# A change to a kernel

A Trainium2 kernel in Tile. Each change is traced through the code before it is run; then its result is given, and at the end why.

## The inputs

From the reference program:

~~~python
D_MODEL = 2048
BATCH = 1
SEQ = 128
DEPTH = 1
DEC_BATCH = 1
DEC_SEQ = 512
PAST_LEN = 128
GRID_W = 64
MIX_W = D_MODEL
GROUP_W = MIX_W // 4
POOL_WINDOWS = (2, 4, 8, 16)
POOL_CH = GROUP_W // len(POOL_WINDOWS)
LRU_W = GROUP_W
LRU_BLOCKS = 8
LRU_BLOCK_W = LRU_W // LRU_BLOCKS
LRU_CONV = 4
LRU_C = 8.0
CM_W = GROUP_W
CM_CONV = 31
NA_HEADS = 8
NA_HEAD_DIM = GROUP_W // NA_HEADS
NA_KH = 8
NA_KW = 16
Q_BLOCK = 128
D_FF = ((8 * D_MODEL // 3 + 255) // 256) * 256
N_MOD = 6
P_POOL = 0
P_LRU_X = P_POOL + GROUP_W
P_LRU_G = P_LRU_X + LRU_W
P_CM = P_LRU_G + LRU_W
P_QKV = P_CM + 2 * CM_W
D_IN = P_QKV + 3 * GROUP_W
EPS = 1e-6
NEG_INF = -1e30
kernel_name = 'hybrid_pool_lru_conv_natten_prefix_step'
~~~

The reference program's inputs, by name, type and shape:

~~~text
x_prompt: float32 [1, 128, 2048]
x_sample: float32 [1, 512, 2048]
cache_k: float32 [1, 1, 128, 8, 64]
cache_v: float32 [1, 1, 128, 8, 64]
state_lru: float32 [1, 1, 2, 512]
c: float32 [1, 2048]
c_ctx: float32 [2048]
w_ada: float32 [1, 2048, 12288]
b_ada: float32 [1, 12288]
g_pre_mix: float32 [1, 2048]
g_post_mix: float32 [1, 2048]
g_pre_ffn: float32 [1, 2048]
g_post_ffn: float32 [1, 2048]
w_in: float32 [1, 2048, 4096]
pool_w: float32 [1, 4, 128, 128]
pool_scale: float32 [1, 512]
lru_conv_w: float32 [1, 4, 512]
lru_conv_b: float32 [1, 512]
lru_gate_w: float32 [1, 2, 2, 8, 64, 64]
lru_gate_b: float32 [1, 2, 2, 512]
lru_lambda: float32 [1, 2, 512]
cm_dw_w: float32 [1, 31, 512]
cm_dw_b: float32 [1, 512]
cm_ln_g: float32 [1, 512]
cm_ln_b: float32 [1, 512]
cm_pw_w: float32 [1, 512, 512]
cm_pw_b: float32 [1, 512]
na_rpb: float32 [1, 8, 15, 31]
w_out: float32 [1, 2048, 2048]
ffn_w1: float32 [1, 2048, 5632]
ffn_w3: float32 [1, 2048, 5632]
ffn_w2: float32 [1, 5632, 2048]
~~~

## The kernel

This version passes the check below. Parts that the changes do not touch are left out, as marked.

~~~python
from contextlib import ExitStack
import concourse.bass as bass
import concourse.tile as tile
from concourse import mybir
from concourse._compat import with_exitstack
F32 = mybir.dt.float32
F32R = mybir.dt.float32r
AF = mybir.ActivationFunctionType
ALU = mybir.AluOpType
AX = mybir.AxisListType
P = 128
D = 2048
TP = 128
TS = 512
T = TP + TS
NT = T // P
# ... lines 17 to 24 stand in the diff
WINDOWS = (2, 4, 8, 16)
SEQS = ((0, TP), (TP, TS))
V_GPM, V_GPF, V_PS, V_LCW, V_LCB, V_LGB, V_LAM, V_H0 = 0, 16, 32, 36, 52, 56, 72, 80
V_DWW, V_DWB, V_LNG, V_LNB, V_PWB, V_BADA = 88, 212, 216, 220, 224, 228
NV = 228 + 96
def f32(ap):
    return ap.bitcast(F32)
class Stream:
    def __init__(self, nc, pools, part_pools):
        self.nc, self.pools, self.part_pools = nc, pools, part_pools
        self.items, self.pieces = [], []
        self.loaded = self.cut = self.at = 0
        self.ahead = 0
        self.out = {k: 0 for k in pools}
        self.part_out = [0] * len(part_pools)
        self.raw, self.parts = {}, {}
    def add(self, src, dims, split, where="raw"):
        j = len(self.items)
        self.items.append((src, dims, split, where))
        self.pieces += [(j, 0), (j, 1)] if split else [(j, None)]
# ... lines 45 to 57 left out
    def load(self):
        while self.loaded < len(self.items):
            src, dims, split, where = self.items[self.loaded]
            pool, most = self.pools[where]
            if self.out[where] >= most:
                return
            t = pool().tile([P, 1024], F32, tag="raw", name=f"raw{self.loaded}")
            self.nc.sync.dma_start(out=self.view(t, dims), in_=src)
            self.raw[self.loaded] = t
            self.out[where] += 1
            self.loaded += 1
    def cut_ahead(self, upto):
        while self.cut <= upto and self.cut < len(self.pieces):
            j, half = self.pieces[self.cut]
            if j >= self.loaded:
                return
            src, dims, split, where = self.items[j]
            if split:
# ... lines 76 to 82 left out
                hi = pool.tile([P, 512], F32R, tag="hi", name=f"hi{self.cut}")
                lo = pool.tile([P, 512], F32R, tag="lo", name=f"lo{self.cut}")
# ... lines 85 to 92 left out
    def take(self, hold=0):
        i = self.at
        for j in [j for j in self.parts if j < i - hold]:
            self.part_out[self.parts.pop(j)[2]] -= 1
        for j in [j for j in self.raw if not self.items[j][2] and j < self.pieces[i][0]]:
            self.raw.pop(j)
            self.out[self.items[j][3]] -= 1
        self.load()
        self.cut_ahead(i)
        self.load()
        self.cut_ahead(i + self.ahead)
        self.load()
        self.at += 1
        j, half = self.pieces[i]
        src, dims, split, where = self.items[j]
        if split:
            hi, lo, _ = self.parts[i]
            d = (dims[0] // 2,) + tuple(dims[1:])
            return self.view(hi, d), self.view(lo, d)
        return self.view(self.raw[j], dims)
@with_exitstack
def backbone(ctx: ExitStack, tc: tile.TileContext, a, outs):
    nc = tc.nc
# ... lines 116 to 126 stand in the diff
        return ps.tile([P, 512], F32, tag="b", name=name)
    def mm(out, lhsT, rhs, start, stop):
        nc.tensor.matmul(out=out, lhsT=lhsT, rhs=rhs, start=start, stop=stop)
    vec = const.tile([P, NV], F32, name="vec")
# ... lines 131 to 134 left out
    cs = const.tile([P, KD, 32], F32, name="cs")
    S1 = const.tile([P, KD, 2], F32, name="S1")
    H1 = const.tile([P, KD, 2], F32, name="H1")
    S2 = const.tile([P, KD, 2], F32, name="S2")
    H2 = const.tile([P, KD, 2], F32, name="H2")
    gm1 = const.tile([P, 512], F32, name="gm1")
    gm2 = const.tile([P, 512], F32, name="gm2")
# ... lines 142 to 151 stand in the diff
    pools = {}
    def scope(name, bufs=1, **kw):
        c = ExitStack()
        return c.enter_context(tc.tile_pool(name=name, bufs=bufs, **kw)), c
    def small(name):
        return smallp.tile([P, 1], F32, tag="r", name=name, bufs=12)
# ... lines 158 to 166 left out
    def rsqrt(r, v, t):
        for _ in rsqrt_steps(r, v, t):
            pass
    def token_sum(b, src, first, last):
        for t in range(NT):
            mm(b[:, t:t + 1], src[:, t * P:(t + 1) * P], ones, first, last)
    def spread(v, name):
        bs = [bank(name + "a"), bank(name + "b")]
        for t in range(NT):
            b, c = (bs[0], t) if t < 3 else (bs[1], t - 3)
            mm(b[:, c * P:(c + 1) * P], v[:, t:t + 1].to_broadcast([P, P]), ident, True, True)
        return bs
# ... lines 179 to 184 stand in the diff
            self.key = key
        def __gt__(self, n):
            return more[self.key] > n
    st = Stream(nc, {"raw": (lambda: rawp, 4), "ada": (lambda: pools["ada"], 5)},
                [(lambda: partp, 4), (lambda: pools["part"], Count("n"))])
    w_in, w_out, w1, w3, w2 = a["w_in"], a["w_out"], a["w1"], a["w3"], a["w2"]
# ... lines 191 to 197 stand in the diff
    for i in range(4):
        order += [("lx", i, 4 + i), ("lg", i, 8 + i)]
    for i in range(4):
        order += [("q", i, 20 + i), ("k", i, 24 + i), ("v", i, 28 + i)]
# ... lines 202 to 204 left out
    TAPS, WAIT, WAIT2 = 3, 3, 3
    N_KEPT = 8
    first_order = [order[n][2] for n in range(31, -1, -1)]
    def step(items, emit):
        for it in items:
            st.add(*it)
        return emit
    def add(pairs):
        return [step(items, emit) for items, emit in pairs]
    def merge(main, side, upto=None):
        upto = upto or len(main)
        out, j = [], 0
        for i, m in enumerate(main):
            out.append(m)
            e = min(len(side), (len(side) * (i + 1) + upto - 1) // upto)
            out += side[j:e]
            j = e
        return out + side[j:]
    fillers = []
    def advance(n=1):
        for _ in range(n):
            for f in list(fillers):
                try:
                    next(f)
                except StopIteration:
                    fillers.remove(f)
# ... lines 231 to 233 left out
    acc_bank = {}
    def ada_steps(m0, sub, dS, dH, vg, then=None):
        def one(k):
            def emit():
                g = st.take()
                if k == 0:
                    acc_bank[m0, sub] = bank(f"ada{m0}_{sub}")
                b = acc_bank[m0, sub]
                for j in range(4):
                    mm(b[32 * j:32 * j + 32, 0:256], cs[:, k, :],
                       g[:, j // 2, 256 * (j % 2):256 * (j % 2) + 256], k == 0, k == KD - 1)
                if k == KD - 1:
                    fillers.append(ada_end(m0, sub, dS, dH, vg, then))
            return [ada_item(m0, sub, k)], emit
        return [one(k) for k in range(KD)]
    def ada_end(m0, sub, dS, dH, vg, then):
        b = acc_bank.pop((m0, sub))
        t = rowp.tile([P, 512], F32, tag="row", name=f"am{m0}_{sub}")
        (nc.vector.tensor_copy if m0 == 0 else nc.scalar.copy)(t[:, 0:256], b[:, 0:256])
        yield
        pt = bank(f"at{m0}_{sub}")
# ... lines 255 to 257 left out
        ks = slice(4 * sub, 4 * sub + 4)
        for m, q0, dst in ((m0, 0, dH), (m0 + 1, 2, dS)):
            bias = vec[:, V_BADA + 16 * m + 4 * sub:V_BADA + 16 * m + 4 * sub + 4].rearrange(
                "p (j b o) -> p j b o", b=2, o=1)
            nc.vector.tensor_tensor(
                out=dst[:, ks, :].rearrange("p (j b) c -> p j b c", b=2),
                in0=pv[:, q0:q0 + 2, :, 0:2], in1=bias.to_broadcast([P, 2, 2, 2]), op=ALU.add)
# ... lines 265 to 267 left out
            in1=vec[:, vg + 4 * sub:vg + 4 * sub + 4].rearrange("p (k o) -> p k o", o=1).to_broadcast([P, 4, 2]),
            op=ALU.mult)
        if then is not None:
# ... lines 271 to 304 stand in the diff
    def gemm_b(b0, b1, hi, lo, ks, first, last):
        for kk, k in enumerate(ks):
            s0, s1 = first and kk == 0, last and kk == len(ks) - 1
            for w, r, x, y in ((hi, Rh, s0, False), (hi, Rl, False, False), (lo, Rh, False, s1)):
                if b0 is not None:
                    mm(b0[:, 0:XA], w[:, kk, :], r[k][:, 0:XA], x, y)
                if b1 is not None:
                    mm(b1[:, 0:T - XA], w[:, kk, :], r[k][:, XA:T], x, y)
    def sb(name):
        return pools["s"].tile([P, T], F32, tag="s", name=name)
# ... lines 315 to 320 left out
    def first_step(i):
        fs = first_order[2 * i:2 * i + 2]
        def emit(e):
            hi, lo = st.take()
            f = fs[e]
            b0, b1 = bank(f"w{f}a"), bank(f"w{f}b")
            gemm_b(b0, b1, hi[:, 0], lo[:, 0], range(KC0), True, True)
            t = sb(f"u{f}")
            nc.scalar.copy(t[:, 0:XA], b0[:, 0:XA])
            nc.scalar.copy(t[:, XA:T], b1[:, 0:T - XA])
            if 2 * i + e < 32 - N_KEPT:
                nc.gpsimd.dma_start(out=ud[f], in_=t)
            else:
                parts[f] = t
            advance()
        src = a["w_in"][i * 2:i * 2 + 2, :, 0:KC0, :].rearrange("f p k c -> p f k c")
# ... lines 337 to 340 left out
    def last_step(n):
        kind, i, f = order[n]
        def emit(g):
# ... lines 344 to 346 left out
            b0, b1 = acc_bank["w"]
            k0 = KC0 + 6 * g
            hi, lo = st.take()
            gemm_b(b0, b1, hi, lo, range(k0, k0 + 3), g == 0, False)
            advance()
            hi, lo = st.take()
# ... lines 353 to 390 left out
    def attention():
# ... lines 392 to 396 left out
        def pre(hp):
# ... lines 398 to 408 left out
            for t in range(4):
                c0, n = cols(t)
# ... lines 411 to 421 left out
            for t in range(4):
                c0, n = cols(t)
# ... lines 424 to 428 left out
            for t in range(4):
                c0, n = cols(t)
# ... lines 431 to 438 left out
        def score(hp, t):
# ... lines 440 to 442 left out
            for e in range(2):
# ... lines 444 to 446 left out
                else:
                    c0, n = cols(t)
# ... lines 449 to 455 left out
            if t == 4:
# ... lines 457 to 461 left out
                for b, pr, s4 in both:
                    nc.scalar.activation(out=pr[:, 0:P], in_=b[:, 0:P], func=AF.Exp, scale=0.125,
                                         bias=s4[:, 0:1], accum_out=s4[:, 1:2])
# ... lines 465 to 586 left out
                cm["sum"] = sb("cmsum")
            if i:
                nc.gpsimd.tensor_tensor(out=cm["sum"], in0=cm["sum"] if i > 1 else cm[0], in1=o, op=ALU.add)
# ... lines 590 to 628 left out
        for _ in range(2):
# ... lines 630 to 677 left out
    def lru():
# ... lines 679 to 705 left out
        def scan(d, i):
            a_, b_, m_ = ri.pop((i, 0)), ri.pop((i, 1)), ms_.pop(i)
# ... lines 708 to 725 left out
        for i in range(4):
# ... lines 727 to 733 left out
            for j, d in ((0, -2), (1, -1), (3, 1)):
                for s0, n in SEQS:
                    lo_, hi_ = max(0, -d), min(n, n - d)
# ... lines 737 to 797 left out
    xt = []
# ... lines 799 to 804 left out
        xt[k] = None
    def h_make(k):
        t = xt[k]
        for cond, s in ((0, slice(0, TP)), (1, slice(TP, T))):
# ... lines 809 to 832 left out
    wbank, mix, gbank = {}, {}, {}
    def wout_step(n, gi, ts):
        y0, kg = kgroups[gi]
        def emit():
            if gi == 0:
                for t in ts:
                    wbank[t] = bank(f"wo{n}_{t}")
            if gi == 5 and 0 in ts:
                gbank["G"] = pools["x"].tile([P, 512], F32, tag="g0", name=f"g0_{n}")
                gate_rows(0, 0, gbank["G"], slice(n * 512, n * 512 + 512))
            for kk in range(2):
                hi, lo = st.take()
                k = y0 + kk
                s0, s1 = gi == 0 and kk == 0, gi == 7 and kk == 1
                for t in ts:
                    tt = slice(t * P, (t + 1) * P)
                    mm(wbank[t], Rh[k][:, tt], hi[:, 0, :], s0, False)
                    mm(wbank[t], Rh[k][:, tt], lo[:, 0, :], False, False)
                    mm(wbank[t], Rl[k][:, tt], hi[:, 0, :], False, s1)
                    if s1:
                        b = wbank.pop(t)
                        cc = slice(n * 512, n * 512 + 512)
                        if t not in mix:
                            mix[t] = pools["x"].tile([P, D], F32, tag="mix", name=f"mix{t}", bufs=5)
                        jk = pools["x"].tile([P, 512], F32, tag="tm", name=f"jk{n}_{t}", bufs=3)
                        nc.scalar.activation(out=jk, in_=b, func=AF.Square, accum_out=ssq[:, t, n:n + 1])
                        g = gbank.pop("G") if t == 0 else gbank[1][:, cc]
                        nc.vector.tensor_tensor(out=mix[t][:, cc], in0=b, in1=g, op=ALU.mult)
                advance()
        return [(w_out[kg, n], (2, 512), True)], emit
    p_wo = [add([wout_step(0, gi, range(NT)) for gi in range(8)])]
# ... lines 864 to 906 stand in the diff
            b = wbank.pop(t)
            cc = slice(n * 512, n * 512 + 512)
            if c == 0:
                if t not in acc:
                    acc[t] = pools["x"].tile([P, D], F32, tag="acc", name=f"acc{t}", bufs=5)
                nc.scalar.copy(acc[t][:, cc], b)
            else:
                nc.vector.tensor_tensor(out=acc[t][:, cc], in0=b, in1=acc[t][:, cc], op=ALU.add)
            if last:
                jk = pools["x"].tile([P, 512], F32, tag="jk", name=f"jf{n}_{t}")
                nc.scalar.activation(out=jk, in_=acc[t][:, cc], func=AF.Square, accum_out=ssq[:, t, n:n + 1])
                g = G2[:, 0 if t == 0 else 1, cc]
                if n < 2:
                    (nc.gpsimd if n else nc.vector).tensor_tensor(out=acc[t][:, cc], in0=acc[t][:, cc], in1=g, op=ALU.mult)
                else:
                    gated[t, n] = tailp.tile([P, 512], F32, tag="gt", name=f"gt{n}_{t}", bufs=4)
                    (nc.gpsimd if n == 2 else nc.vector).tensor_tensor(out=gated[t, n], in0=acc[t][:, cc], in1=g, op=ALU.mult)
                if n == 3:
# ... lines 925 to 946 stand in the diff
                for t in range(NT):
                    for i in range(8):
                        if i % 4 == 0:
                            wbank[t] = bank(f"f2l_{i}_{t}")
# ... lines 951 to 957 stand in the diff
        nc.vector.tensor_scalar(out=e, in0=e, scalar1=1.0 / D, scalar2=EPS, op0=ALU.mult, op1=ALU.add)
        nc.vector.tensor_scalar(out=v, in0=ssq[:, t, 3:4], scalar1=1.0 / D, scalar2=e,
                                op0=ALU.mult, op1=ALU.add)
        rsqrt(rs, v, w)
        for n in (2, 3, 0, 1):
            cc = slice(n * 512, n * 512 + 512)
            o = acc[t][:, cc]
            if n == 0 or (n == 1 and t < NT - 1):
                nc.scalar.activation(out=o, in_=o, func=AF.Copy, scale=rs)
                nc.gpsimd.tensor_tensor(out=o, in0=o, in1=x2s[t][:, cc], op=ALU.add)
            else:
                nc.vector.scalar_tensor_tensor(out=o, in0=gated.pop((t, n)) if n >= 2 else o, scalar=rs,
                                               in1=x2s[t][:, cc], op0=ALU.mult, op1=ALU.add)
            if n % 2:
                cw = slice((n - 1) * 512, (n + 1) * 512)
                nc.sync.dma_start(out=y_all[t * P:(t + 1) * P, cw], in_=acc[t][:, cw])
    def rms_scale(t, n, name, at=0):
        v, r, w = small("v" + name), small("r" + name), small("w" + name)
        nc.vector.tensor_reduce(out=v, in_=ssq[:, t, at:at + n], axis=AX.X, op=ALU.add)
        nc.vector.tensor_scalar(out=v, in0=v, scalar1=1.0 / D, scalar2=EPS, op0=ALU.mult, op1=ALU.add)
        rsqrt(r, v, w)
# ... lines 979 to 1000 stand in the diff
    def decay():
        lam = vec[:, V_LAM:V_LAM + 8]
        z, s_, q_, p_, m_ = (sm[:, i, :] for i in range(5))
# ... lines 1004 to 1006 left out
        nc.scalar.activation(out=z, in_=z, func=AF.Exp, scale=-1.0)
        nc.vector.tensor_scalar(out=s_, in0=z, scalar1=2.0, scalar2=None, op0=ALU.add)
        yield
        nc.vector.reciprocal(out=s_, in_=s_)
        nc.vector.tensor_tensor(out=s_, in0=s_, in1=z, op=ALU.mult)
        yield
        nc.vector.tensor_tensor(out=q_, in0=s_, in1=s_, op=ALU.mult)
        nc.vector.tensor_scalar(out=p_, in0=q_, scalar1=1.0 / 17, scalar2=1.0 / 15, op0=ALU.mult, op1=ALU.add)
        yield
        for n in (13, 11, 9, 7, 5, 3, 1):
            nc.vector.tensor_tensor(out=p_, in0=p_, in1=q_, op=ALU.mult)
# ... lines 1018 to 1049 left out
    st.ahead = 12
# ... lines 1051 to 1053 left out
    ada_ctx.close()
    fillers += [mixers()]
    pool_f = pooling()
    for e, main in zip(p_c1, is_main):
        e()
        if main:
            advance()
            if ready.get(("v", 3)) and pool_f not in fillers and not ready.get("pool"):
                fillers.append(pool_f)
                ready["pool"] = True
    ready["w_in"] = True
    for i in range(4):
        put_f32(Y_LRU + i, y_lru.pop(i))
    run(p_wo[0][0:4])
    drain()
    for i in range(4):
        put_f32(Y_ATT + i, y_att.pop(i))
    s_ctx.close()
    pools["x"], x_ctx = scope("xp")
    pools["part"], part_ctx = scope("partx", 4)
    more["n"] = 4
    G = pools["x"].tile([P, D], F32, tag="G", name="G")
    gate_rows(0, 1, G)
    gbank[1] = G
    run(p_wo[0][4:])
    run(p_wo[1])
    dgs, x_next = {}, {}
    def x_load(t, n):
        if t < NT:
            x = pools["x"].tile([P, 512], F32, tag="xt", name=f"xm{t}_{n}", bufs=4)
            nc.gpsimd.dma_start(out=x, in_=a["x"][t * P:(t + 1) * P, n * 512:(n + 1) * 512])
            x_next[t, n] = x
    def chain_a(t):
        xp = pools["x"]
        rs = rms_scale(t, 4, f"m{t}")
        for n in range(4):
            cc = slice(n * 512, n * 512 + 512)
            nc.vector.scalar_tensor_tensor(out=mix[t][:, cc], in0=mix[t][:, cc], scalar=rs, in1=x_next.pop((t, n)),
                                           op0=ALU.mult, op1=ALU.add)
            x_load(t + 1, n)
            if n == 1:
                yield
        nc.gpsimd.dma_start(out=x2d[t], in_=mix[t])
        for n in range(4):
            cc = slice(n * 512, n * 512 + 512)
            jk = xp.tile([P, 512], F32, tag="tm", name=f"jm{n}_{t}", bufs=3)
            nc.scalar.activation(out=jk, in_=mix[t][:, cc], func=AF.Square, accum_out=ssq[:, t, 4 + n:5 + n])
        yield
        r2 = rms_scale(t, 4, f"n{t}", 4)
        dg = xp.tile([P, P], F32, tag="dg", name=f"dg{t}", bufs=2)
        nc.vector.tensor_scalar(out=dg, in0=ident, scalar1=r2, scalar2=None, op0=ALU.mult)
        dgs[t] = dg
        yield
    def chain_b(t):
        cond = 0 if t == 0 else 1
        xp = pools["x"]
        dg = dgs.pop(t)
        tt = slice(t * P, (t + 1) * P)
        for kq in range(4):
            b = bank(f"tp{t}_{kq}")
# ... lines 1114 to 1158 stand in the diff
        gate_rows(1, cond, G2[:, cond, :])
    x2s = []
    for t in range(NT):
        x = tailp.tile([P, D], F32, name=f"x2_{t}")
        nc.gpsimd.dma_start(out=x, in_=x2d[t])
# ... lines 1164 to 1174 stand in the diff
    + [x + i for i in range(3, -1, -1) for x in (8, 4)] + [x + i for i in range(3, -1, -1) for x in (16, 12)]
)
_CONST = {}
def _constants():
    import numpy as np
    if not _CONST:
        m = np.full((8, 16, 3, 32), -1e30, np.float32)
        for ty, t in enumerate((0, 1, 3)):
            for cl in range(16):
                s = min(max(16 * t + cl - 8, 0), 48) - (16 * t - 8)
                m[:, cl, ty, s:s + 16] = 0.0
        _CONST["cst"] = np.concatenate([np.eye(128, dtype=np.float32), m.reshape(128, 96)], axis=1)
        inv = np.zeros((4, 640), np.float32)
        for g, w in enumerate(WINDOWS):
            for s0, n in SEQS:
                pos = np.arange(n)
                lo, hi = np.clip(pos - w // 2, 0, n), np.clip(pos - w // 2 + w, 0, n)
                inv[g, s0:s0 + n] = 1.0 / (hi - lo)
        _CONST["inv"] = inv
    return _CONST
def _layout(x):
    import numpy as np
    A = {k: np.asarray(v) for k, v in x.items()}
    fm = lambda v, n: np.moveaxis(v.reshape(v.shape[:-1] + (n, 128)), -1, 0).reshape(128, -1)
    o = {}
    xa = np.concatenate([A["x_prompt"][0], A["x_sample"][0]], axis=0)
    o["x"] = xa
    o["xT"] = xa.T.reshape(16, 128, 640)
# ... lines 1203 to 1214 stand in the diff
    o["pw_w"] = A["cm_pw_w"][0]
    o["pool_w"] = A["pool_w"][0]
    gw = A["lru_gate_w"][0].reshape(4, 4, 2, 64, 64)
    bd = np.zeros((4, 4, 2, 64, 2, 64), np.float32)
    for e in range(2):
        bd[:, :, e, :, e, :] = gw[:, :, e]
    o["gate_w"] = bd.reshape(16, 128, 128).transpose(1, 0, 2)
    wide = np.zeros((8, 15, 48), np.float32)
    wide[:, :, 8:39] = A["na_rpb"][0]
    rp = np.stack([wide[:, :, 15 - cl:47 - cl] for cl in range(16)]).reshape(16, 8, 480)
    o["rpb"] = np.stack([rp[:, :, (7 - r) * 32:(7 - r) * 32 + 256] for r in range(8)]).reshape(128, 8, 256)
    ba = A["b_ada"][0]
    rows = np.zeros((2, 2, 128, 512), np.float32)
    for i, (m, g) in enumerate(((2, "g_post_mix"), (5, "g_post_ffn"))):
        rows[i, 0] = np.repeat(ba[m * 2048:(m + 1) * 2048].reshape(4, 512), 32, axis=0)
        rows[i, 1] = np.repeat(A[g][0].reshape(4, 512), 32, axis=0)
    o["rows"] = rows
# ... lines 1232 to 1241 left out
def kernel(**inputs):
# ... lines 1243 to 1252 left out
    for i, shape in enumerate(((T, D), (TP, 512), (TP, 512), (2, 512))):
        outs.append(nc.dram_tensor(f"out_{i}_dram", shape, F32, kind="ExternalOutput").ap())
# ... lines 1255 to 1260 left out
~~~

## The check

Each version is built for the chip and then run in the instruction-level simulator with its race detector on. The run must end, and the outputs must be finite and agree with the reference within bounds. A version can fail by a data race, a semaphore race, a deadlock, NaN or inf, wrong values, a read of memory that it has not written, or a refusal by the build. The simulator fills memory that was never written with NaN and refuses most reads of bytes that still belong to an earlier tile. Tile gives a tile its slot at its first write; tiles of one tag take their slots in the order in which the code first writes them, while other ready work may be reordered; a deadlock over slots is found when the kernel is built.

## Change 1, to the kernel above

~~~diff
--- before.py
+++ after.py
@@ -17,8 +17,10 @@
 KD = D // P
 KH = 4
 NFF = 44
-CF = 4
-NC = NFF // CF
+TH = T // 2
+KP = KD // 2
+CHUNKS = (8, 8, 8, 8, 8, 4)
+NC = len(CHUNKS)
 XA = 384
 EPS = 1e-6
 GW = 64
@@ -116,11 +118,14 @@
     y_all, o_k, o_v, o_st = outs
     pool = lambda name, bufs=1, **kw: ctx.enter_context(tc.tile_pool(name=name, bufs=bufs, **kw))
     const = pool("const")
-    rawp = pool("rawp", 4)
-    partp = pool("partp", 4)
-    rowp = pool("rowp", 2)
-    rctx = ExitStack()
-    resid = rctx.enter_context(tc.tile_pool(name="resid", bufs=1, side="right"))
+    smallp = pool("smallp")
+    wctx = ExitStack()
+    rawp = wctx.enter_context(tc.tile_pool(name="rawp", bufs=4))
+    partp = wctx.enter_context(tc.tile_pool(name="partp", bufs=4))
+    rowp = wctx.enter_context(tc.tile_pool(name="rowp", bufs=2))
+    rhctx, rlctx = ExitStack(), ExitStack()
+    rhp = rhctx.enter_context(tc.tile_pool(name="rhp", bufs=1, side="right"))
+    rlp = rlctx.enter_context(tc.tile_pool(name="rlp", bufs=1, side="right"))
     ps = pool("ps", 8, space=bass.MemoryType.PSUM)
     dram = pool("dram", 1, space=bass.MemoryType.DRAM)
     def bank(name):
@@ -142,10 +147,9 @@
     lc = const.tile([P, 2, 8], F32, name="lc")
     sm = const.tile([P, 8, 8], F32, name="sm")
     ssq = const.tile([P, NT, 8], F32, name="ssq")
-    smallp = pool("smallp")
     mask = cst[:, P:P + 96].rearrange("p (t j) -> p t j", t=3)
-    RhG = [resid.tile([P, 4, T], F32R, name=f"RhG{k}") for k in range(KD // 4)]
-    RlG = [resid.tile([P, 4, T], F32R, name=f"RlG{k}") for k in range(KD // 4)]
+    RhG = [rhp.tile([P, 4, T], F32R, name=f"RhG{k}") for k in range(KD // 4)]
+    RlG = [rlp.tile([P, 4, T], F32R, name=f"RlG{k}") for k in range(KD // 4)]
     Rh = [RhG[k // 4][:, k % 4, :] for k in range(KD)]
     Rl = [RlG[k // 4][:, k % 4, :] for k in range(KD)]
     HALF = (slice(0, XA), slice(XA, T))
@@ -179,6 +183,7 @@
     ud = dram.tile([32, P, T], F32, name="ud")
     x2d = dram.tile([NT, P, D], F32, name="x2d")
     gd = dram.tile([2, 2, D], F32, name="gd")
+    ggd = dram.tile([NFF // 2, P, 2, T], F32, name="ggd")
     more = {"n": 0}
     class Count:
         def __init__(self, key):
@@ -191,7 +196,7 @@
     def ada_item(m0, sub, k):
         return (a["w_mod"][m0 // 3, sub, k], (2, 512), False, "ada" if m0 == 0 else "raw")
     def gate_item(m, half, k):
-        return (a["w_gate"][m // 3, half, k], (1024,), False)
+        return (a["w_gate"][m // 3, half, k], (4, 256), False)
     order = []
     for i in range(4):
         order += [("ca", i, 12 + i), ("cg", i, 16 + i)]
@@ -271,34 +276,32 @@
             for k in range(4 * sub, 4 * sub + 4):
                 then(k)
                 yield
-    def gate_steps(m, dst, row, burst=KD):
+    def gate_steps(m, dst, row):
         def one(k, half):
+            cc = slice(half * 256, half * 256 + 256)
             def emit():
-                if k % burst == 0 and half == 0:
-                    acc_bank[m] = bank(f"gate{m}_{k}")
-                if k == (KD - 4 if burst == KD else 0) and half == 0:
-                    rws = [rowp.tile([P, 512], F32, tag="row", name=f"row{m}_{i}") for i in range(2)]
+                if k == 0:
+                    acc_bank[m] = bank(f"gate{m}_{half}")
+                if k == KD - 4:
+                    rws = [rowp.tile([P, 512], F32, tag="row", name=f"row{m}_{half}_{i}") for i in range(2)]
                     for i in range(2):
-                        nc.gpsimd.dma_start(out=rws[i], in_=a["rows"][row, i])
+                        nc.gpsimd.dma_start(out=rws[i][:, cc], in_=a["rows"][row, i, :, cc])
                     acc_bank[m, "rows"] = rws
                 b = acc_bank[m]
                 g = st.take()
-                for j in range(2):
-                    q = 2 * half + j
-                    mm(b[32 * q:32 * q + 32, :], cs[:, k, :], g[:, 512 * j:512 * j + 512],
-                       k % burst == 0, k % burst == burst - 1)
-                if k % burst == burst - 1 and half == 1:
+                for q in range(4):
+                    mm(b[32 * q:32 * q + 32, 0:256], cs[:, k, :], g[:, q, :], k == 0, k == KD - 1)
+                if k == KD - 1:
                     b = acc_bank.pop(m)
-                    rws = acc_bank[m, "rows"]
-                    nc.vector.tensor_tensor(out=dst, in0=b, in1=rws[0] if k < burst else dst, op=ALU.add)
-                    if k == KD - 1:
-                        nc.vector.tensor_tensor(out=dst, in0=dst, in1=rws[1], op=ALU.mult)
-                        acc_bank.pop((m, "rows"))
+                    rws = acc_bank.pop((m, "rows"))
+                    nc.vector.tensor_tensor(out=dst[:, cc], in0=b[:, 0:256], in1=rws[0][:, cc], op=ALU.add)
+                    nc.vector.tensor_tensor(out=dst[:, cc], in0=dst[:, cc], in1=rws[1][:, cc], op=ALU.mult)
+                    if half:
                         for cond in range(2):
                             nc.gpsimd.dma_start(out=gd[row, cond].rearrange("(q x) -> q x", q=4),
                                                 in_=dst[cond:P:32, :])
             return [gate_item(m, half, k)], emit
-        return [one(k, half) for k in range(KD) for half in range(2)]
+        return [one(k, half) for half in range(2) for k in range(KD)]
     u = {}
     parts = {}
     ready = {}
@@ -864,43 +867,163 @@
     p_wo.append(add([wout_step(1, gi, range(NT)) for gi in range(8)]))
     for ts in ((0, 1, 2), (3, 4)):
         p_wo.append(add([wout_step(n, gi, ts) for n in (2, 3) for gi in range(8)]))
-    gh, gl, acc, hb, late, gated = {}, {}, {}, {}, [], {}
-    def ff1_step(f, which, kh, part="XY"):
-        wsrc = w1 if which == 0 else w3
-        def emit():
-            key = f, which
-            if kh == 0:
-                b = hb.get(key, [None, None])
-                for i, p_ in enumerate("XY"):
-                    if p_ in part:
-                        b[i] = bank(f"h{which}_{f}{p_}")
-                hb[key] = b
-            b0, b1 = hb[key]
-            for h in range(2):
-                hi, lo = st.take()
-                k0 = kh * 8 + h * 4
-                gemm_b(b0 if "X" in part else None, b1 if "Y" in part else None, hi, lo,
-                       range(k0, k0 + 4), k0 == 0, k0 == 12)
-                advance(1)
-            if kh == 1 and "Y" in part:
-                hb.pop(key)
-                fp = pools["x"]
-                if which == 0:
-                    s = fp.tile([P, T], F32, tag="si", name=f"si{f}", bufs=2)
-                    nc.scalar.activation(out=s[:, 0:XA], in_=b0[:, 0:XA], func=AF.Silu)
-                    nc.scalar.activation(out=s[:, XA:T], in_=b1[:, 0:T - XA], func=AF.Silu)
-                    hb["s"] = s
-                else:
-                    s = hb["s"]
-                    nc.vector.tensor_tensor(out=s[:, 0:XA], in0=b0[:, 0:XA], in1=s[:, 0:XA], op=ALU.mult)
-                    nc.vector.tensor_tensor(out=s[:, XA:T], in0=b1[:, 0:T - XA], in1=s[:, XA:T], op=ALU.mult)
-                    gh[f] = fp.tile([P, T], F32R, tag="gh", name=f"gh{f}", bufs=6)
-                    gl[f] = fp.tile([P, T], F32R, tag="gl", name=f"gl{f}", bufs=6)
-                    nc.scalar.copy(gh[f], s)
-                    nc.vector.tensor_tensor(out=gl[f], in0=s, in1=f32(gh[f]), op=ALU.subtract)
-        return [(wsrc[f, :, kh * 8:kh * 8 + 8, :], (8, P), True)], emit
+    NP = 7
+    TOKENS = (((0, 0), (1, 1), ALU.add), ((0, 1), (1, 1), ALU.subtract), ((0, 0), None, None),
+              ((1, 0), (0, 0), ALU.subtract), ((0, 0), (0, 1), ALU.add), ((1, 1), None, None),
+              ((1, 0), (1, 1), ALU.add))
+    WEIGHTS = (((0, 0), (1, 1), ALU.add, False), ((1, 0), (1, 1), ALU.add, False), ((0, 1), (1, 1), ALU.subtract, False),
+               ((0, 1), (0, 0), ALU.add, True), ((1, 1), None, None, True), ((1, 0), (0, 0), ALU.subtract, True),
+               ((0, 0), None, None, True))
+    BLOCKS = ((0, 0), (1, 1), (1, 0), (0, 1))
+    ch, cl, hal = [None] * NP, [None] * NP, [None, None]
+    units = [(p, wh) for p in range(NFF // 2) for wh in range(2)]
+    raw, half, held, cs_, bk = {}, {}, {}, {}, {}
+    N_W, N_HI = 5, 3
+    room = {"w": 0, "hi": 0, "plain": 0, "most": 2, "extra": []}
+    at = {"load": 0}
+    def slot(name, dt=F32, tag="w", own=False):
+        if dt == F32 and room["extra"] and not own:
+            return room["extra"].pop(0), "extra"
+        most = N_W if tag == "w" else N_HI
+        if room[tag] >= most or (dt == F32 and room["plain"] >= room["most"]):
+            return None
+        room[tag] += 1
+        room["plain"] += dt == F32
+        return pools["w"].tile([P, KP, P], dt, tag=tag, name=name, bufs=most), ("plain" if dt == F32 else tag)
+    def give(got):
+        if got[1] == "extra":
+            room["extra"].append(got[0])
+        elif got[1] == "plain":
+            room["plain"] -= 1
+            room["w"] -= 1
+        else:
+            room[got[1]] -= 1
+    def load_weights(upto=None):
+        while at["load"] < min(4 * len(units), upto or 9999):
+            if upto is None and len(room["extra"]) + min(room["most"] - room["plain"], N_W - room["w"]) < 2:
+                return
+            u_, b_ = divmod(at["load"], 4)
+            p, wh = units[u_]
+            kf = BLOCKS[b_]
+            got = slot(f"B{kf[0] + 1}{kf[1] + 1}_{wh}_{p}", own=upto is not None and kf[1] == 0)
+            assert got is not None, "no room for a block"
+            nc.sync.dma_start(out=got[0], in_=(w1 if wh == 0 else w3)[p, kf[0], kf[1]])
+            raw[u_, kf] = got
+            at["load"] += 1
+    def weight_sum(s):
+        u_, i = divmod(s, NP)
+        x, y, op, last = WEIGHTS[i]
+        for kf in (x, y):
+            if kf is not None and (u_, kf) not in raw:
+                load_weights()
+                assert (u_, kf) in raw, ("no room for a block", s, room, list(raw))
+        bx = raw[u_, x]
+        t = bx
+        if y is not None:
+            if not last:
+                t = slot(f"t{i}_{u_}")
+                assert t is not None, "no room for a sum"
+            nc.vector.tensor_tensor(out=t[0], in0=bx[0], in1=raw[u_, y][0], op=op)
+        if last:
+            raw.pop((u_, x))
+        hi = slot(f"hi{i}_{u_}", F32R, "hi")
+        nc.scalar.copy(hi[0], t[0])
+        half[s] = (t, hi)
+    def weight_low(s):
+        t, hi = half.pop(s)
+        u_, i = divmod(s, NP)
+        lo = slot(f"lo{i}_{u_}", F32R)
+        assert lo is not None, "no room for a part"
+        nc.vector.tensor_tensor(out=lo[0], in0=t[0], in1=f32(hi[0]), op=ALU.subtract)
+        give(t)
+        held[s] = (hi, lo)
+    def product(s):
+        u_, i = divmod(s, NP)
+        hi, lo = held.pop(s)
+        on = i in (1, 3)
+        if on:
+            b = bk[u_, i - 1]
+        else:
+            b = bk[u_, i] = bank(f"m{i}_{u_}")
+        o = b[:, 0:TH]
+        for j in range(KP):
+            mm(o, hi[0][:, j, :], ch[i][:, j, :], not on and j == 0, False)
+            mm(o, hi[0][:, j, :], cl[i][:, j, :], False, False)
+        for j in range(KP):
+            mm(o, lo[0][:, j, :], ch[i][:, j, :], False, j == KP - 1)
+        give(lo)
+        give(hi)
+    def gather(s):
+        u_, i = divmod(s, NP)
+        p, wh = units[u_]
+        c = cs_[wh]
+        c11, c12, c21, c22 = c[:, 0, 0:TH], c[:, 1, 0:TH], c[:, 0, TH:T], c[:, 1, TH:T]
+        b = (bk[u_, 0] if i == 0 else bk[u_, 2] if i == 2 else bk.pop((u_, i - 1 if i in (1, 3) else i)))[:, 0:TH]
+        def plus(o):
+            nc.vector.tensor_tensor(out=o, in0=b, in1=o, op=ALU.add)
+        def minus(o):
+            nc.vector.scalar_tensor_tensor(out=o, in0=b, scalar=-1.0, in1=o, op0=ALU.mult, op1=ALU.add)
+        if i == 0:
+            nc.scalar.copy(c22, b)
+        elif i == 1:
+            nc.scalar.copy(c11, b)
+        elif i == 2:
+            nc.scalar.copy(c12, b)
+        elif i == 3:
+            plus(c22)
+        elif i == 4:
+            plus(c12)
+            minus(c11)
+        elif i == 5:
+            plus(c11)
+            nc.scalar.copy(c21, b)
+        else:
+            plus(c21)
+            minus(c22)
+            if wh == 0:
+                nc.scalar.activation(out=c, in_=c, func=AF.Silu)
+            else:
+                nc.vector.tensor_tensor(out=c, in0=c, in1=cs_[0], op=ALU.mult)
+                nc.gpsimd.dma_start(out=ggd[p], in_=c)
+    def token_sums(i):
+        x, y, op = TOKENS[i]
+        blk = lambda q, t, k: hal[t][:, 4 * q + k:4 * q + 4:2, :]
+        srcs = []
+        for q in range(4):
+            qs = slice(2 * q, 2 * q + 2)
+            src, got = blk(q, *x), None
+            if y is not None:
+                got = slot(f"ts{i}_{q}")
+                v = got[0].rearrange("p a b -> p (a b)")[:, 0:2 * TH].rearrange("p (a b) -> p a b", a=2)
+                nc.vector.tensor_tensor(out=v, in0=src, in1=blk(q, *y), op=op)
+                src = v
+            nc.scalar.copy(ch[i][:, qs, :], src)
+            srcs.append((qs, src, got))
+            if q:
+                token_low(i, *srcs[q - 1])
+        token_low(i, *srcs[3])
+    def token_low(i, qs, src, got):
+        nc.vector.tensor_tensor(out=cl[i][:, qs, :], in0=src, in1=f32(ch[i])[:, qs, :], op=ALU.subtract)
+        if got is not None:
+            give(got)
+    gh, gl, acc, late, gated = {}, {}, {}, [], {}
+    F0 = [sum(CHUNKS[:c]) for c in range(NC)]
+    def g_load(p):
+        if p < NFF // 2:
+            r = pools["x"].tile([P, 2, T], F32, tag="graw", name=f"graw{p}", bufs=2)
+            nc.gpsimd.dma_start(out=r, in_=ggd[p])
+            gh["raw", p] = r
+    def g_split(p):
+        r = gh.pop(("raw", p))
+        for e in range(2):
+            f = 2 * p + e
+            gh[f] = pools["g"].tile([P, T], F32R, tag="gh", name=f"gh{f}")
+            gl[f] = pools["g"].tile([P, T], F32R, tag="gl", name=f"gl{f}")
+            nc.scalar.copy(gh[f], r[:, e, :])
+            nc.vector.tensor_tensor(out=gl[f], in0=r[:, e, :], in1=f32(gh[f]), op=ALU.subtract)
     def ff2_step(c, n, kg):
         cc = slice(n * 512, n * 512 + 512)
+        cf = CHUNKS[c]
         last = c == NC - 1
         by_tile = last and n >= 2
         def evac(t, n):
@@ -925,22 +1048,22 @@
                     final(t)
         def part(t, kk, hi, lo):
             tt = slice(t * P, (t + 1) * P)
-            f = c * CF + kk
+            f = F0[c] + kk
             mm(wbank[t], gh[f][:, tt], hi[:, 0, :], kk == 0, False)
             mm(wbank[t], gh[f][:, tt], lo[:, 0, :], False, False)
-            mm(wbank[t], gl[f][:, tt], hi[:, 0, :], False, kk == 3)
+            mm(wbank[t], gl[f][:, tt], hi[:, 0, :], False, kk == cf - 1)
         def emit():
             for h in range(2):
                 kk = 2 * kg + h
                 if by_tile:
-                    late.append(st.take(hold=len(late)))
+                    late.append(st2.take(hold=len(late)))
                     continue
-                hi, lo = st.take()
+                hi, lo = st2.take()
                 for t in range(NT):
                     if kk == 0:
                         wbank[t] = bank(f"f2_{c}_{n}_{t}")
                     part(t, kk, hi, lo)
-                    if kk == 3:
+                    if kk == cf - 1:
                         evac(t, n)
                 advance(1)
             if len(late) == 8:
@@ -951,7 +1074,7 @@
                         part(t, i % 4, *late[i])
                         if i % 4 == 3:
                             evac(t, 2 + i // 4)
-        return [(w2[c * CF // 2 + kg, n], (2, 512), True)], emit
+        return [(w2[F0[c] // 2 + kg, n], (2, 512), True)], emit
     def final(t):
         e, v, rs, w = small(f"ef{t}"), small(f"vf{t}"), small(f"rf{t}"), small(f"wf{t}")
         nc.vector.tensor_reduce(out=e, in_=ssq[:, t, 0:3], axis=AX.X, op=ALU.add)
@@ -979,22 +1102,7 @@
         return r
     def gate_rows(row, cond, to, cols=slice(0, D)):
         nc.gpsimd.dma_start(out=to, in_=gd[row, cond:cond + 1, cols].to_broadcast([P, cols.stop - cols.start]))
-    XYF = [(0, 0), (0, 1), (1, 0), (1, 1)]
-    p_x = add([ff1_step(f, wh, kh, "X") for f, wh in XYF for kh in range(2)])
-    p_y = add([ff1_step(f, wh, kh, "Y") for f, wh in XYF for kh in range(2)])
-    ff = []
-    gate2 = gate_steps(5, gm2, 1, 2)
-    for c in range(NC + 1):
-        g1 = []
-        if c < NC:
-            for f in range(c * CF, c * CF + CF):
-                if f >= 2:
-                    g1 += [ff1_step(f, wh, kh) for wh in range(2) for kh in range(2)]
-        g2 = [] if c == 0 else [ff2_step(c - 1, n, kg) for n in range(4) for kg in range(2)]
-        if c < NC:
-            ff.append(add(g1[0:4] + g2 + merge(g1[4:], gate2[4 * c - 4:4 * c] if c else [])))
-        else:
-            ff.append(add(g2))
+    p_g2 = add(gate_steps(5, gm2, 1))
     def run(lst):
         for e in lst:
             e()
@@ -1114,45 +1222,130 @@
             for j in range(4):
                 k = 4 * kq + j
                 mm(b[:, j * P:(j + 1) * P], mix[t][:, k * P:(k + 1) * P], dg, True, True)
-            tm = xp.tile([P, 512], F32, tag="tm", name=f"tm{t}_{kq}", bufs=3).rearrange("p (j c) -> p j c", j=4)
             for j in range(4):
                 k = 4 * kq + j
-                nc.scalar.activation(out=tm[:, j, :], in_=b[:, j * P:(j + 1) * P], func=AF.Identity,
-                                     scale=S2[:, k, cond:cond + 1], bias=H2[:, k, cond:cond + 1])
-            nc.vector.tensor_copy(RhG[kq][:, :, tt], tm)
-            (nc.gpsimd if kq % 2 else nc.vector).tensor_tensor(
-                out=RlG[kq][:, :, tt], in0=tm, in1=f32(RhG[kq][:, :, tt]), op=ALU.subtract)
+                for h in range(2):
+                    lo_, hi_ = max(t * P, h * TH), min((t + 1) * P, (h + 1) * TH)
+                    if lo_ < hi_:
+                        nc.scalar.activation(out=hal[h][:, k, lo_ - h * TH:hi_ - h * TH],
+                                             in_=b[:, j * P + lo_ - t * P:j * P + hi_ - t * P], func=AF.Identity,
+                                             scale=S2[:, k, cond:cond + 1], bias=H2[:, k, cond:cond + 1])
             yield
-    def chains(ts):
-        yield from chain_a(ts[0])
-        for _ in range(WAIT):
-            yield
-        for i, t in enumerate(ts):
-            if i + 1 < len(ts):
-                yield from chain_a(ts[i + 1])
-            elif len(ts) > 2:
-                for _ in range(WAIT2):
-                    yield
-            yield from chain_b(t)
+    def chains_a(ts):
+        for t in ts:
+            yield from chain_a(t)
+    def chains_ab():
+        for kind, t in ((0, 3), (1, 0), (1, 1), (0, 4), (1, 2), (1, 3), (1, 4)):
+            yield from (chain_b if kind else chain_a)(t)
     for n in range(4):
         x_load(0, n)
     run(p_wo[2])
     drain()
-    fillers.append(chains((0, 1, 2)))
+    fillers.append(chains_a((0, 1, 2)))
     run(p_wo[3])
     drain()
-    fillers.append(chains((3, 4)))
-    run(p_x[:-1])
-    more["n"] = 0
-    run(p_x[-1:])
+    rlctx.close()
+    rhctx.close()
+    h1p, h1_ctx = scope("h1p", side="right")
+    hal[1] = h1p.tile([P, KD, TH], F32, name="hb")
+    h0p, h0_ctx = scope("h0p", side="right")
+    hal[0] = h0p.tile([P, KD, TH], F32, name="ha")
+    fillers.append(chains_ab())
+    for e in p_g2:
+        e()
+        advance()
     drain()
     part_ctx.close()
     x_ctx.close()
+    wctx.close()
+    cpool, c_ctx = scope("cpool")
+    for i in range(NP - 2):
+        ch[i] = cpool.tile([P, KP, TH], F32R, name=f"ch{i}")
+        cl[i] = cpool.tile([P, KP, TH], F32R, name=f"cl{i}")
+    pools["w"], w_ctx = scope("wp")
+    cs_[0] = pools["w"].tile([P, 2, T], F32, name="c0")
+    ex, ex_ctx = scope("ex")
+    room["extra"] = [ex.tile([P, KP, P], F32, name=f"ex{i}") for i in range(5)]
+    n = NP * len(units)
+    def up(s_):
+        if s_ + 2 < n:
+            weight_sum(s_ + 2)
+        if s_:
+            gather(s_ - 1)
+        if s_ + 2 < n:
+            weight_low(s_ + 2)
+        product(s_)
+    load_weights(4)
+    token_sums(0)
+    weight_sum(0)
+    weight_low(0)
+    token_sums(1)
+    weight_sum(1)
+    weight_low(1)
+    for s_ in range(NP):
+        i = s_ + 2
+        if i == 5:
+            h0_ctx.close()
+            c5, c5_ctx = scope("c5", side="right")
+            ch[5] = c5.tile([P, KP, TH], F32R, name="ch5")
+            cl[5] = c5.tile([P, KP, TH], F32R, name="cl5")
+        if i == 6:
+            assert len(room["extra"]) == 5
+            room["extra"], room["most"] = [], 3
+            ex_ctx.close()
+            c6, c6_ctx = scope("c6")
+            ch[6] = c6.tile([P, KP, TH], F32R, name="ch6")
+            cl[6] = c6.tile([P, KP, TH], F32R, name="cl6")
+        if i < NP:
+            token_sums(i)
+        if i == 6:
+            room["most"] = 2
+            hv = hal[1].rearrange("p a b -> p (a b)")
+            cs_[1] = hv[:, 0:2 * T].rearrange("p (a b) -> p a b", a=2)
+            room["extra"] = [hv[:, 2 * T + x * KP * P:2 * T + (x + 1) * KP * P].rearrange("p (a b) -> p a b", a=KP)
+                             for x in range(3)]
+        up(s_)
+        if i >= 6:
+            load_weights()
+    for s_ in range(NP, n):
+        up(s_)
+        load_weights()
+    gather(n - 1)
+    c6_ctx.close()
+    w_ctx.close()
+    c_ctx.close()
+    c5_ctx.close()
+    h1_ctx.close()
+    raw2, raw2_ctx = scope("raw2", 4)
+    part2, part2_ctx = scope("part2", 4)
     pools["x"], f_ctx = scope("fp")
-    run(p_y)
-    for c in range(NC):
-        run(ff[c])
-    rctx.close()
+    pools["g"], g_ctx = scope("gp", 16, side="right")
+    st2 = Stream(nc, {"raw": (lambda: raw2, 4)}, [(lambda: part2, 4), (lambda: pools["part"], Count("n"))])
+    st = st2
+    ff = [add([ff2_step(c, n, kg) for n in range(4) for kg in range(CHUNKS[c] // 2)]) for c in range(NC)]
+    st2.ahead = 4
+    st2.load()
+    more["n"] = 0
+    g_load(0)
+    g_load(1)
+    for p in range(CHUNKS[0] // 2):
+        g_split(p)
+        g_load(p + 2)
+    for c in range(NC - 1):
+        todo = list(range(F0[c + 1] // 2, (F0[c + 1] + CHUNKS[c + 1]) // 2)) if c + 1 < NC - 1 else []
+        for i, e in enumerate(ff[c]):
+            e()
+            if todo and i % 3 == 2:
+                p = todo.pop(0)
+                g_split(p)
+                g_load(p + 2)
+        for f in range(F0[c], F0[c] + CHUNKS[c]):
+            gh.pop(f), gl.pop(f)
+    g_ctx.close()
+    pools["g"], g_ctx = scope("gq", 4)
+    for p in range(F0[NC - 1] // 2, NFF // 2):
+        g_split(p)
+        g_load(p + 2)
     tailp, t_ctx = scope("tailp", side="right")
     G2 = tailp.tile([P, 2, D], F32, name="G2")
     for cond in range(2):
@@ -1164,11 +1357,14 @@
         x2s.append(x)
     pools["part"], part_ctx = scope("partx2", 4, side="right")
     more["n"] = 4
-    run(ff[NC])
+    run(ff[NC - 1])
     more["n"] = 0
     part_ctx.close()
     t_ctx.close()
+    g_ctx.close()
     f_ctx.close()
+    part2_ctx.close()
+    raw2_ctx.close()
     ms.__exit__(None, None, None)
 _IN_ORDER = (
     [3, 2, 1, 0] + [x + i for i in range(3, -1, -1) for x in (28, 24, 20)]
@@ -1203,12 +1399,13 @@
     o["ct"] = np.stack([A["c_ctx"], A["c"][0]], axis=-1).reshape(16, 128, 2).transpose(1, 0, 2).reshape(128, 32)
     wa = A["w_ada"][0].reshape(16, 128, 6, 2048)
     o["w_mod"] = wa[:, :, [0, 1, 3, 4]].reshape(16, 128, 2, 2, 4, 512).transpose(2, 4, 0, 1, 3, 5)
-    o["w_gate"] = wa[:, :, [2, 5]].reshape(16, 128, 2, 2, 1024).transpose(2, 3, 0, 1, 4)
+    o["w_gate"] = wa[:, :, [2, 5]].reshape(16, 128, 2, 4, 2, 256).transpose(2, 4, 0, 1, 3, 5)
     o["w_in"] = A["w_in"][0].reshape(16, 128, 32, 128).transpose(2, 1, 0, 3)[_IN_ORDER]
     cut = lambda w: w.reshape(-1, 2, 128, 4, 512).transpose(0, 3, 2, 1, 4)
     o["w_out"] = cut(A["w_out"][0])
-    o["w1"] = A["ffn_w1"][0].reshape(16, 128, 44, 128).transpose(2, 1, 0, 3)
-    o["w3"] = A["ffn_w3"][0].reshape(16, 128, 44, 128).transpose(2, 1, 0, 3)
+    blocks = lambda w: w.reshape(8, 2, 128, 22, 2, 128).transpose(3, 1, 4, 2, 0, 5)
+    o["w1"] = blocks(A["ffn_w1"][0])
+    o["w3"] = blocks(A["ffn_w3"][0])
     o["w2"] = cut(A["ffn_w2"][0])
     o["ck"] = A["cache_k"][0, 0].reshape(128, 512).T
     o["cv"] = A["cache_v"][0, 0].reshape(128, 512)
~~~

### Trace

**Step 1. Hunks in order.**
- Constants: `TH`=320, `KP`=8, `CHUNKS`=(8,8,8,8,8,4), `NC`=6.
- Pools: `smallp` moves before the weight pools. `rawp`, `partp`, `rowp` go under `wctx`, and `resid` becomes `rhp` and `rlp`.
- DRAM tile `ggd` [22,P,2,T] is new. `gate_item` dims become (4,256), and `gate_steps` is half-outer with bank columns 0:256.
- `ff1_step` gives way to seven products per unit: tags `w` (5), `hi` (3), extras, banks `m{i}`.
- `ff2_step` takes uneven chunks and `st2`. `chain_b` writes `hal`. Chain order, pool scopes and the tail change.
- Layouts of `w_gate`, `w1`, `w3` change.

**Step 2. Gate layout.** The array is [m, half, 16, 128, 4, 256], column = 512q + 256·half + x. Matmul q writes partitions 32q..32q+31, columns 0:256, and the result goes to `dst[:, cc]`. That matches `rows`, where only `cc` is written and only `cc` is read. `gd` is written under `if half:`, after both halves. Each q has its own quadrant, so the four `start` flags at k=0 do not clear one another; the Trainium skill's PSUM page makes the zero region bank × written quadrant. `(4, 256)` is another two-dim view of 1024; `view` is left out. How the first gate is merged with the `am` row tiles is also left out.

**Step 3. Is the seven-product algebra right?** `blk(q, *x)` reads x as (token half, k half), so A[t,k]; weights are B[k,f]. The products are M0=(A00+A11)(B00+B11), M1=(A01−A11)(B10+B11), M2=A00(B01−B11), M3=(A10−A00)(B01+B00), M4=(A00+A01)B11, M5=A11(B10−B00), M6=(A10+A11)B00.
Gather: c22=M0; c11=M0+M1, accumulated in one bank; c12=M2; c22+=M2+M3; c12+=M4, c11−=M4; c11+=M5, c21=M5; c21+=M6, c22−=M6. Those are the four correct blocks.
In-place sums are flagged `True` at i=3 (B01), 4 (B11), 5 (B10), 6 (B00), each that block's last use.

**Step 4. Block indices.** `w1[p,k,f]` is [128,8,128], entry j being k-chunk 2j+k. `hal[t][:, 4q+k:4q+4:2]` gives chunks 4q+k and 4q+k+2, i.e. j=2q, 2q+1, stored at `qs`. f is 256p+128·f+x, so `r[:, e, :]` is column block 2p+e. All agree.

**Step 5. Accumulating after a read.** `gather(0)` copies bank `m0`, then `product(1)` writes with start False. Is that legal? Product 0 set the bits on 320 columns and no later start touches that bank. On hardware, the PSUM page allows a synchronised read mid-group and gives `last_mm` no effect. The shared tile orders copy and matmul. 320 fp32 fit one bank.

**Step 6. Slots, counted.** `load_weights(4)`: (0,0) and (1,0) own `w` slots, the others use extras; w=2, plain=2, extra=3. Token sums hold at most two extras. After sums 0 and 1: w=4, hi=2.
- s=0: lo makes w=5, hi=3; product returns w=4, hi=2.
- s=1: (0,1) returns, extra=4. s=2: (1,1) returns, extra=5.
- s=3: (1,0) returns, w=3, plain=1.
- s=4: the assert finds 5. Token sum 6 under `most`=3 peaks at w=5, plain=3. Then (0,0) returns and product gives w=2. Unit 1 loads three blocks into extras and one into `w`: w=3, plain=1.
- s=5,6,7: t makes w=4, the hi tile 3; lo makes w=5; back to w=3.
- s=8: (0,1) returns, unit 2's (0,0) loads. s=9, 10, 11: an extra returns and one block loads each.
- s=12..14 repeat w=5. s=15..17 reload unit 3 in extras, s=18 its (0,1) in `w`, which is unit 1's state again.

The cycle repeats to s=307; `s_ + 2 < n` stops the tail. No assert fires and no slot is over-asked.

**Step 7. Lifetimes of `hal`.** `hal[0]` closes at s=3; its last reader is token sum 4 at s=2, and sums 5 and 6 use t=1 only. The `hal[1]` views become `cs_[1]` and extras after sum 6. 1280+3072=4352 ≤ 5120. Both are views of one tracked tile, so overwrites wait for the readers. The fill splits t=2 at column 320, and all of t=0..4 run before `drain()` ends.

**Step 8. Do three `dg` tiles deadlock on `bufs=2`?** `chains_a((0,1,2))` writes dg0, dg1, dg2 before any `chain_b`, and dg3 precedes `chain_b(0)` too. dg2 waits for dg0's release, i.e. the matmuls of `chain_b(0)`. Those need mix0, dg0 and banks. None depends on dg2: the evacuations are `nc.scalar.activation` into `hal`, whose space waits only on the w_out matmuls. Even with Vector held at dg2, two w_out banks, one gate bank and four `tp0` banks make 7 of 8. dg3 waits for `chain_b(1)`, which likewise needs neither dg2 nor dg3. It stalls but does not cycle.

**Step 9. Space.** The Strassen phase: `cpool` 100 KiB, `wp` 5+20+12=37, `ex` 20, h1 and h0 40, giving 197 KiB. c5 and c6 replace h0 and ex one for one. The passing version's w_out phase: raw 16, part 16, row 4, mix 40, G 8, g0 2, tm 6, xt 8, dg 1, partx 16, resid 80, also 197 KiB. In bytes both are 201,728 over the same const and small tiles, so the new peak equals one that already fit. The w2 phase: 16+16+52+80=164 KiB; the tail: 104+80=184 KiB.

**Step 10. Pool order.** Left: part, x, wctx close; cpool, wp, ex open; ex closes, c6 opens; c6, wp, cpool close. Right: rlp, rhp close; h1, h0 open; h0 closes, c5 opens; c5, h1 close. Tail: gp (right) closes, gq opens left, tailp and partx2 right; they close in reverse. All are nested properly. What `ms` is stays in left-out lines.

**Step 11. Second GEMM.** F0=(0,8,16,24,32,40). Chunk 0 splits p 0..3. c=0..3 pop four pairs at i=2,5,8,11, reaching p=19, whose `g_load(21)` is last. Pairs 20 and 21 split into `gq` (4). 16 slots hold two chunks of 8. `late` collects n=2,3 × 4 = 8 pieces, matching `i % 4` with cf=4, and part slots are 4+4. `st = st2` precedes the `add` calls, so the items enter the new stream.
`ggd` is written by `gather` for wh=1 before any `g_load`, and DRAM tile tracking orders them.

**Step 12. Weighing.** No fault was found. The riskiest new access is `product(1)`/`product(3)` continuing in a bank already read. The `dg` pressure is the next risk, closed by `chain_b` needing no later `dg`. Seven-product rounding on hi/lo splits should stay small. The forecast is a pass.

Verdict before the run: it passes the check (chance of passing: 77 in 100).

### Result

The version deadlocked.

~~~text
DeadlockException: Deadlock detected!
Tile dg2_9079 (needed by I-9080, InstTensorScalarPtr from kernel.py::1212) is waiting for a slot of tag 'dg' of pool 'xp' (bufs=2); all of that tag's slots are held by dg0_8923, dg1_9000.
Tile raw284_9095 (needed by I-9096, InstDMACopy from kernel.py::67) is waiting for a slot of tag 'raw' of pool 'rawp' (bufs=4); all of that tag's slots are held by raw280_8904, raw281_8956, raw282_9006, raw283_9060.
Tile xm4_0_9340 (needed by I-9341, InstDMACopy from kernel.py::1192) is waiting for a slot of tag 'xt' of pool 'xp' (bufs=4); all of that tag's slots are held by xm3_0_9026, xm3_1_9029, xm3_2_9042, xm3_3_9045.
If the tiles on a line above must be live at the same time, raise bufs= for their tag or give some of them another tag.
  line 1452, in kernel: with tile.TileContext(nc) as tc:
~~~

## Why change 1 failed

Another version passed the same check. Against the failing version:

~~~diff
--- before.py
+++ after.py
@@ -940,14 +940,10 @@
     def product(s):
         u_, i = divmod(s, NP)
         hi, lo = held.pop(s)
-        on = i in (1, 3)
-        if on:
-            b = bk[u_, i - 1]
-        else:
-            b = bk[u_, i] = bank(f"m{i}_{u_}")
+        b = bk[u_, i] = bank(f"m{i}_{u_}")
         o = b[:, 0:TH]
         for j in range(KP):
-            mm(o, hi[0][:, j, :], ch[i][:, j, :], not on and j == 0, False)
+            mm(o, hi[0][:, j, :], ch[i][:, j, :], j == 0, False)
             mm(o, hi[0][:, j, :], cl[i][:, j, :], False, False)
         for j in range(KP):
             mm(o, lo[0][:, j, :], ch[i][:, j, :], False, j == KP - 1)
@@ -958,17 +954,19 @@
         p, wh = units[u_]
         c = cs_[wh]
         c11, c12, c21, c22 = c[:, 0, 0:TH], c[:, 1, 0:TH], c[:, 0, TH:T], c[:, 1, TH:T]
-        b = (bk[u_, 0] if i == 0 else bk[u_, 2] if i == 2 else bk.pop((u_, i - 1 if i in (1, 3) else i)))[:, 0:TH]
+        b = bk.pop((u_, i))[:, 0:TH]
         def plus(o):
             nc.vector.tensor_tensor(out=o, in0=b, in1=o, op=ALU.add)
         def minus(o):
             nc.vector.scalar_tensor_tensor(out=o, in0=b, scalar=-1.0, in1=o, op0=ALU.mult, op1=ALU.add)
         if i == 0:
             nc.scalar.copy(c22, b)
+            nc.scalar.copy(c11, b)
         elif i == 1:
-            nc.scalar.copy(c11, b)
+            plus(c11)
         elif i == 2:
             nc.scalar.copy(c12, b)
+            plus(c22)
         elif i == 3:
             plus(c22)
         elif i == 4:
@@ -1178,8 +1176,8 @@
         put_f32(Y_ATT + i, y_att.pop(i))
     s_ctx.close()
     pools["x"], x_ctx = scope("xp")
-    pools["part"], part_ctx = scope("partx", 4)
-    more["n"] = 4
+    pools["part"], part_ctx = scope("partx", 3)
+    more["n"] = 3
     G = pools["x"].tile([P, D], F32, tag="G", name="G")
     gate_rows(0, 1, G)
     gbank[1] = G
@@ -1208,7 +1206,7 @@
             nc.scalar.activation(out=jk, in_=mix[t][:, cc], func=AF.Square, accum_out=ssq[:, t, 4 + n:5 + n])
         yield
         r2 = rms_scale(t, 4, f"n{t}", 4)
-        dg = xp.tile([P, P], F32, tag="dg", name=f"dg{t}", bufs=2)
+        dg = xp.tile([P, P], F32, tag="dg", name=f"dg{t}", bufs=5)
         nc.vector.tensor_scalar(out=dg, in0=ident, scalar1=r2, scalar2=None, op0=ALU.mult)
         dgs[t] = dg
         yield
~~~

`chains_a((0,1,2))` creates `dg0`, `dg1` and `dg2` with no `chain_b` between them, while `dg` has `bufs=2`. The old `chains` ran `chain_b(0)` before `chain_a(2)`, so two slots were enough.

`chain_a` yields three times and `wout_step` advances twice, so `dg2` is written on the ninth advance, in the fifth of the sixteen steps of `run(p_wo[3])`. `dg0` is freed only by the matmuls of `chain_b(0)`, which the code issues after that run, a `drain()` and `chain_a(3)`. The rest of `p_wo[3]` still needs Vector: for the `mix[t]` products, and most likely for the split subtracts that feed its matmuls and free `raw` slots (the cut's body is left out).

The likely cycle is: Vector is held at `dg2`, the cuts behind it do not run, so the w_out matmuls stop. `chain_b(0)` stands behind those, and `dg0` stays live. The message does not name the edges, but the four `xm3` tiles fit, since their readers are the Vector operations of `chain_a(3)`, and `raw280` to `raw283` fit if their cuts use Vector behind `dg2`.

The rule that tag slots go in code order comes from the stated check; the held slots come from the message. `bufs=5` gives each `dg` its own slot and cures this. The passing version also gives products 1 and 3 banks of their own, a change that the message does not ask for. Four would cover the most live at once (not run). `partx` at 3 with `more["n"] = 3` gives back 4 KiB against 1.5 KiB added, likely to make room.

On a chip. The build stops while the instructions are being ordered, so no program exists and nothing reaches a chip.

The trace in hindsight. Step 8 asked the right question and closed it wrongly. It says "Even with Vector held at dg2, two w_out banks, one gate bank and four `tp0` banks make 7 of 8", and "None depends on dg2". It counted banks and the direct operands of `chain_b(0)`, and took the remaining w_out matmuls as able to finish. Those matmuls take `hi, lo = st.take()`, whose parts are made by later cuts, and their results leave through `nc.vector.tensor_tensor(out=mix[t][:, cc], in0=b, in1=g, op=ALU.mult)`. The products of those matmuls sit behind `dg2` on Vector, and so most likely do the cuts' subtracts. The bank count is wrong too: with Vector held in the fifth step, the products of both n=2 and n=3 are held, so four w_out banks stay live, not two, and its own sum becomes nine of eight.

Counting the advances would have placed `dg2` in the fifth of sixteen steps, with `chain_b(0)` behind the rest. Step 8 itself noted that the `hal` space waits on the w_out matmuls. Its "It stalls but does not cycle" is false, and so is step 12's claim that `dg` is "closed by `chain_b` needing no later `dg`".

Where engines issue in the order of the code, as in a `tc.manual_schedule` region, and a reorder puts more first writes of a tag ahead of the first release than `bufs` allows, list everything the code issues between the blocked write and the releasing reader, and check whether any of it uses the blocked write's engine, including split or copy helpers that feed matmuls.
